# A change to a kernel

A Trainium2 kernel in Tile. Each change is traced through the code before it is run; then its result is given, and at the end why.

## The inputs

From the reference program:

~~~python
D_MODEL = 2048
BATCH = 1
SEQ = 256
DEPTH = 1
A_HEADS = 4
A_DK = 256
A_DV = 512
B_HEADS = 16
B_DK = 128
B_DV = 128
CONV_K = 5
CHUNK = 64
N_BRANCH = 2
D_FF = -(-8 * D_MODEL // (3 * 256)) * 256
EPS = 1e-6
ADA_SCALE = 0.5
A_QK = A_HEADS * A_DK
A_V = A_HEADS * A_DV
B_QKV = 2 * B_HEADS * B_DK + B_HEADS * B_DV
B_V = B_HEADS * B_DV
IN_SIZES = (
    A_QK,
    A_QK,
    A_V,
    A_V,
    2 * A_HEADS,
    2 * A_HEADS,
    B_QKV,
    B_V,
    2 * B_HEADS,
    2 * B_HEADS,
    N_BRANCH * D_MODEL,
)
IN_SPLITS = tuple(int(s) for s in np.cumsum(IN_SIZES)[:-1])
D_IN = int(sum(IN_SIZES))
kernel_name = 'hybrid_mlstm_gdn_bidir_block'
_drawn_inputs = setup_inputs
def setup_inputs(seed: int = 0) -> dict:
    key = jax.random.key(seed)
    ks = jax.random.split(key, 24)
    f32 = jnp.float32
    nrm = lambda k, shape, s: jax.random.normal(k, shape, f32) * s
    gain = lambda k, shape: 1.0 + 0.02 * jax.random.normal(k, shape, f32)
    dt = jnp.exp(jax.random.uniform(ks[10], (DEPTH, 2, B_HEADS), f32, np.log(1e-3), np.log(1e-1)))
    return {
        'x': nrm(ks[0], (BATCH, SEQ, D_MODEL), 1.0),
        'c': nrm(ks[1], (BATCH, D_MODEL), 1.0),
        'ada_w': nrm(ks[2], (DEPTH, D_MODEL, 6 * D_MODEL), ADA_SCALE * D_MODEL ** -0.5),
        'ada_b': nrm(ks[3], (DEPTH, 6 * D_MODEL), 0.02),
        'norm_mix_w': gain(ks[4], (DEPTH, D_MODEL)),
        'w_in': nrm(ks[5], (DEPTH, D_MODEL, D_IN), D_MODEL ** -0.5),
        'mlstm_b_i': nrm(ks[6], (DEPTH, 2, A_HEADS), 0.1),
        'mlstm_b_f': jnp.linspace(3.0, 6.0, A_HEADS, dtype=f32) + nrm(ks[7], (DEPTH, 2, A_HEADS), 0.1),
        'mlstm_norm_w': gain(ks[8], (DEPTH, A_V)),
        'gdn_conv_w': nrm(ks[9], (DEPTH, CONV_K, B_QKV), CONV_K ** -0.5),
        'gdn_A_log': jnp.log(jax.random.uniform(ks[11], (DEPTH, 2, B_HEADS), f32, 1.0, 16.0)),
        'gdn_dt_bias': dt + jnp.log(-jnp.expm1(-dt)),
        'gdn_norm_w': gain(ks[12], (DEPTH, B_V)),
        'w_branch_a': nrm(ks[13], (DEPTH, A_V, D_MODEL), A_V ** -0.5),
        'w_branch_b': nrm(ks[14], (DEPTH, B_V, D_MODEL), B_V ** -0.5),
        'w_out': nrm(ks[15], (DEPTH, D_MODEL, D_MODEL), D_MODEL ** -0.5),
        'norm_ffn_w': gain(ks[16], (DEPTH, D_MODEL)),
        'w_gate_up': nrm(ks[17], (DEPTH, D_MODEL, 2 * D_FF), D_MODEL ** -0.5),
        'w_down': nrm(ks[18], (DEPTH, D_FF, D_MODEL), D_FF ** -0.5),
        'norm_final_w': gain(ks[19], (D_MODEL,)),
    }
def setup_inputs(seed=0):
    import zlib
    import numpy as np
    out = dict(_drawn_inputs(seed))
    spreads = {}
    factors = {'norm_mix_w': 8.0,
     'mlstm_b_i': 8.0,
     'mlstm_norm_w': 8.0,
     'gdn_A_log': 3.093,
     'gdn_norm_w': 8.0,
     'norm_ffn_w': 8.0,
     'norm_final_w': 2.913}
    for name, (base, spread) in spreads.items():
        noise = np.random.default_rng([zlib.crc32(name.encode()), seed]).standard_normal(out[name].shape)
        drawn = base * np.exp(spread * noise) if base else spread * noise
        out[name] = __import__('jax').numpy.asarray(drawn.astype(out[name].dtype))
    for name, factor in factors.items():
        out[name] = (out[name] * factor).astype(out[name].dtype)
    return out
~~~

## The kernel

This version passes the check below. Parts that the changes do not touch are left out, as marked.

~~~python
from contextlib import ExitStack
import numpy as np
import concourse.bass as bass
import concourse.tile as tile
from concourse import mybir
from concourse._compat import with_exitstack
F32 = mybir.dt.float32
F32R = mybir.dt.float32r
AF = mybir.ActivationFunctionType
ALU = mybir.AluOpType
PSUM = bass.MemoryType.PSUM
P = 128
T = 256
D = 2048
KB = D // P
EPS = 1e-6
NH_A, DK_A, DV_A = 4, 256, 512
NH_B, DK_B = 16, 128
# ... lines 19 to 21 left out
GRP = 4
N0 = 4 + 3 * GRP
# ... lines 24 to 33 left out
CS_ID = 128
# ... lines 35 to 42 left out
def hybrid_block(ctx: ExitStack, tc: tile.TileContext, xr, nfr, crow, pk_d, cst_d, ada2, ada4, win0, winb, wint, wba, wbb, wo, wgu, wd, out, dbg=None):
    nc = tc.nc
    V, S, G, PE = nc.vector, nc.scalar, nc.gpsimd, nc.tensor
    def pool(stack, name, bufs=1, **kw):
# ... lines 47 to 49 left out
    rows_p = pool(ctx, "rows")
# ... lines 51 to 55 left out
    def big(p, dt, name):
        return p.tile([P, KB, T], dt, tag="b16", name=name)
    def order(ins, yes=True):
        return tc.keep_in_program_order(ins) if yes else ins
    def gps(name):
        return g_ps.tile([P, 512], F32, tag="g", name=name)
    row_c = crp.tile([P, D + 2], F32, name="crow")
# ... lines 63 to 65 left out
    c1 = st.tile([1, D], F32, tag="raw", bufs=3, name="c1")
    S.dma_start(c1, crow.unsqueeze(0))
    S.dma_start(cst[:, CS_ID : CS_ID + P], cst_d[:, CS_ID : CS_ID + P])
    pkn = cp.tile([P, KB], F32, name="pkn")
    S.dma_start(pkn, pk_d[:, PK_NMIX : PK_NFFN])
    S.dma_start(cst[:, CS_SGN:], cst_d[:, CS_SGN:])
    ident = cst[:, CS_ID : CS_ID + P]
# ... lines 73 to 78 left out
    mods = cp.tile([P, 2, 2, KB], F32R, name="mods")
    epsc = cp.tile([P, 1], F32, name="epsc")
    V.memset(epsc, EPS)
    mod = cp.tile([P, 64], F32, name="mod")
    V.memset(row_c[:, D:], 1.0)
# ... lines 84 to 88 left out
    def ask():
        part, b = unasked.pop(0)
        home = homes.pop(0)
        raw = home.tile([P, D], F32, tag="ada", name=f"ada{part}_{b}")
        order(nc.sync.dma_start(raw, ada4[part - 2, b]))
        asked.append([part, b, raw, home, 0])
    def add():
        part, b, raw, home, _ = asked.pop(0)
        homes.append(home)
        c = (part - 2) * KB + b
        order(V.scalar_tensor_tensor(raw, raw, 1.0, row_c[:, :D], ALU.mult, ALU.mult, accum_out=mod[:, c : c + 1]))
        if b == KB - 1:
            c, o = slice((part - 2) * KB, (part - 1) * KB), PK_ADAB + part * KB
            V.tensor_tensor(mod[:, c], mod[:, c], pk[:, o : o + KB], ALU.add)
    def ada_parts(*parts):
        unasked.extend((part, b) for part in parts for b in range(KB))
    def raw_tile(shape, name):
        return st.tile(shape, F32, tag="raw", bufs=3, name=name)
    behind = []
    def settle(keep=0, only=None):
        now = [f for f in behind if only is None or f.__name__ == only]
        for f in now[: len(now) - keep]:
            behind.remove(f)
# ... lines 112 to 118 stand in the diff
                ask()
            add()
            n -= 1
    def pump():
        count[0] += 1
        for a in asked:
            a[-1] += 1
        if every[0] and count[0] % every[0] == 0:
            owed[0] = 1
        more = bool(unasked and every[0] and homes)
        if asked and owed[0] and asked[0][-1] > 2 and not held[0]:
            owed[0] = 0
            add()
        if more:
            ask()
    def fjob(name, src, done):
        ps = acc_ps.tile([P, 512], F32, tag="acc", name=f"acc_{name}")
        o = ps[:, :T]
        raw = raw_tile([P, KB, P], f"raw_{name}")
        nc.sync.dma_start(raw, src)
        for k0 in range(0, KB, 8):
            wh = st.tile([P, 8, P], F32R, tag="wh", bufs=3, name=f"wh_{name}_{k0}")
# ... lines 141 to 147 stand in the diff
                PE.matmul(o, wh[:, k], woven(hl[:, kk]), start=False, stop=False)
                PE.matmul(o, wl[:, k], woven(hh[:, kk]), start=False, stop=kk == KB - 1)
            pump()
            if k0:
                done(o.rearrange("p (c h) -> p h c", h=2))
            yield True
    def woven(a, n=2):
        return a.rearrange("p (h c) -> p c h", h=n)
    def tjob(name, chunks, xh, xl, done, early=0, by_token=None, steps=1, late=2, lead=None, parts=((0, slice(0, 512)), (1, slice(0, 512)))):
        raws = {}
        def halves(u, k0):
            if u not in raws:
                raws[u] = raw_tile([P, 4, 512], f"raw_{name}_{u}")
                nc.sync.dma_start(raws[u], chunks[u])
            home = lead if lead and not u else st
            wh = home.tile([P, 2, 512], F32R, tag="wh", bufs=2 if home is lead else 3, name=f"wh_{name}_{u}_{k0}")
# ... lines 164 to 170 stand in the diff
        for i, q in enumerate(todo[:early]):
            made.append(halves(*q))
            if steps > 1 or i == early - 1:
                yield True
        ps = [acc_ps.tile([P, 512], F32, tag="acc", name=f"acc_{name}_{t}") for t in range(2)]
        last = 4 * len(chunks) - 1
        if by_token:
            ends, todo = todo[-late:], todo[:-late]
        if lead:
            for t in range(2):
                for k in range(4):
                    hi, lo = (woven(a[:, k % 2]) for a in made[k // 2])
# ... lines 183 to 191 stand in the diff
        for n, (u, k0) in enumerate(todo):
            wh, wl = made.pop(0) if made else halves(u, k0)
            for k in range(2):
                kk = 4 * u + k0 + k
                for t in range(2):
                    c = slice(t * P, (t + 1) * P)
                    order(PE.matmul(ps[t], xh[:, kk, c], woven(wh[:, k]), start=kk == 0, stop=False), early and steps > 1)
                    PE.matmul(ps[t], xl[:, kk, c], woven(wh[:, k]), start=False, stop=False)
                    PE.matmul(ps[t], xh[:, kk, c], woven(wl[:, k]), start=False, stop=kk == last)
            pump()
            if k0:
                if u == len(chunks) - 1:
                    done(ps)
            yield True
            if early and steps > 1:
                if n + early < len(todo):
                    made.append(halves(*todo[n + early]))
                yield True
        if by_token:
            w = [halves(*q) for q in ends]
            by_token()
            for i, (t, part) in enumerate(parts):
# ... lines 214 to 217 left out
                for k in range(2 * late):
                    kk = last + 1 - 2 * late + k
                    wh, wl = (woven(a[:, k % 2])[:, part.start // 2 : part.stop // 2] for a in w[k // 2])
                    PE.matmul(o, xh[:, kk, c], wh, start=i == 2 and not k, stop=False)
                    PE.matmul(o, xl[:, kk, c], wh, start=False, stop=False)
                    PE.matmul(o, xh[:, kk, c], wl, start=False, stop=kk == last)
# ... lines 224 to 226 left out
        for _ in job:
            pass
    fills = []
    def fill(n=1):
        while n and fills:
            if next(fills[0], None):
                n -= 1
            else:
                fills.pop(0)
    def split(hi, lo, v):
        S.activation(hi, v, AF.Copy)
        V.tensor_tensor(lo, v, hi.bitcast(F32), ALU.subtract)
    bT = cp.tile([P, 2, 32], F32, name="bT")
    eT = cp.tile([P, 2, 2, 8], F32, name="eT")
    mT = cp.tile([P, 2, 2, 8], F32, name="mT")
    alpha_d = tc.dram_tile([2, NH_B, T], F32, name="alpha_d")
    mal_d = tc.dram_tile([2, NH_A, T], F32, name="mal_d")
    kq_d = [tc.dram_tile([4, P, T], F32, name=f"kq_d{h}") for h in range(NH_A)]
    v_d = [tc.dram_tile([P, 2, 512], F32, name=f"v_d{h}") for h in range(NH_A)]
    o_d = [tc.dram_tile([P, 2, 512], F32, name=f"o_d{h}") for h in range(NH_A)]
    ma_d = [tc.dram_tile([P, 2, 512], F32, name=f"ma_d{g}") for g in range(4)]
# ... lines 248 to 254 stand in the diff
    fr = pool(sf, "fr", side="right")
    Dm = cst[:, CS_D : CS_D + 384]
    heads, parts = {}, {}
    npad = [0]
    NB = 6
    NP_ = 4
    pads = []
    for i in range(NP_):
        pd = fr.tile([P, T + 4], F32, name=f"pad{i}")
        G.memset(pd, 0.0)
        pads.append(pd)
    als = {}
    def decay_load(h):
        al = als[h] = fr.tile([P, 2, T + 8], F32, tag="al", bufs=2, name=f"al{h}")
        order(G.memset(al[:, :, 0:8], 0.0))
        order(G.dma_start(al[:, :, 8:], alpha_d[:, h].partition_broadcast(P)))
    def gdn_conv(h, j, ps, pin=False):
# ... lines 272 to 282 left out
        if ps is not None:
            S.activation(pd[:, 2 : T + 2].rearrange("p (h c) -> p h c", h=2), ps, AF.Copy)
        settle(1)
        cv = fr.tile([P, T], F32, tag="cv", bufs=2, name=f"cv{h}_{j}")
        S.activation(cv, pd[:, 2 : T + 2], AF.Copy, scale=w[2])
        for i in (0, 1, 3, 4):
            order(V.scalar_tensor_tensor(cv, pd[:, i : i + T], w[i], cv, ALU.mult, ALU.add), pin)
# ... lines 290 to 302 left out
    def keep_f(dst, name):
        def done(ps):
            ev = evp.tile([P, T], F32, tag="evf", bufs=2, name=f"ev_{name}")
            S.activation(ev.rearrange("p (h c) -> p h c", h=2), ps, AF.Copy)
            S.dma_start(dst, ev)
        return done
    def z_job(g, early=0):
# ... lines 310 to 313 left out
        return tjob(f"z{g}", [wint[g, u] for u in range(4)], hh, hl, done, early)
    def b_job(h, j):
        return fjob(f"b{h}_{j}", winb[3 * (h - GRP) + j], lambda ps: gdn_conv(h, j, ps))
    def a_qk(h, j):
        return fjob(f"a{h}_{j}", winb[36 + 4 * h + j], keep_f(kq_d[h][j], f"a{h}_{j}"))
    def a_vo(i, h):
        return tjob(
            f"{'vo'[i]}{h}", [wint[4 + 4 * i + h, u] for u in range(4)], hh, hl,
            keep((v_d, o_d)[i][h], (AF.Copy, AF.Sigmoid)[i], f"{'vo'[i]}{h}"),
# ... lines 323 to 331 left out
    def evict(o):
        if o <= 3 * GRP:
            S.activation(pads[(o - 1) % NP_][:, 2 : T + 2], first[o], AF.Copy)
    def gates(w0, zz, first):
        evict(1)
        order(V.tensor_scalar(zz, first[0], pk[:, PK_GB : PK_GB + 1], sgn, ALU.add, ALU.mult))
# ... lines 338 to 341 left out
        order(S.activation(u, u, AF.Exp, scale=-1.0))
# ... lines 343 to 347 left out
        order(V.tensor_scalar(den, u, 2.0, None, ALU.add))
# ... lines 349 to 351 left out
        G.memset(tr, 0.0)
# ... lines 353 to 362 left out
        for c in (15, 13, 11, 9):
            V.scalar_tensor_tensor(poly, poly, 2.0 / c, s2, ALU.add, ALU.mult)
# ... lines 365 to 367 left out
        for c in (7, 5, 3):
            V.scalar_tensor_tensor(poly, poly, 2.0 / c, s2, ALU.add, ALU.mult)
        V.scalar_tensor_tensor(poly, poly, 2.0, u, ALU.add, ALU.mult)
        sp = w0.tile([P, T], F32, name="sp")
        V.scalar_tensor_tensor(sp, zz, 0.0, poly, ALU.max, ALU.add)
        V.tensor_scalar(sp, sp, ea, -1.0, ALU.mult, ALU.mult)
        def factors():
            order(S.activation(s2[32:64], sp[32:64], AF.Exp))
            G.dma_start(alpha_d.rearrange("d h t -> (d h) t"), s2[32:64])
# ... lines 377 to 382 left out
        G.memset(mm[64:72], 0.0)
        R = slice(64, 72)
        V.tensor_tensor_scan(mm[R, 0, 1:], fi[R], zz[R], 0.0, ALU.add, ALU.max)
        V.tensor_tensor_scan(mm[R, 1, 0:T][:, ::-1], fi[R, ::-1], zz[R, ::-1], 0.0, ALU.add, ALU.max)
        ex = w0.tile([P, 2, 3, T], F32, name="ex")
        for v, (cur, prev) in enumerate(((mm[R, 0, 1:], mm[R, 0, 0:T]), (mm[R, 1, 0:T], mm[R, 1, 1:]))):
            V.tensor_tensor(ex[R, v, 0], fi[R], prev, ALU.add)
            V.tensor_tensor(ex[R, v, 0], ex[R, v, 0], cur, ALU.subtract)
            V.tensor_scalar(ex[R, v, 1], cur, -1.0, None, ALU.mult)
            V.tensor_tensor(ex[R, v, 2], zz[R], cur, ALU.subtract)
            yield
        def weights():
            order(S.activation(ex[R], ex[R], AF.Exp))
            for v in range(2):
                r0 = 64 + 4 * v
                G.dma_start(mal_d[v], ex[r0 : r0 + 4, v, 0])
# ... lines 399 to 403 left out
        ev0 = w0.tile([P, D + 2], F32, tag="ra", bufs=5, name="ev0")
        for j in range(3):
            S.activation(ev0[:, j * T : (j + 1) * T], first[13 + j], AF.Copy)
# ... lines 407 to 409 left out
        ptr = gps("ptr")
        for v in range(2):
            for t in range(2):
                c0 = (v * 2 + t) * P
                PE.transpose(ptr[:, c0 : c0 + P], tr[:, v, t * P : (t + 1) * P], ident)
# ... lines 415 to 420 left out
    with ExitStack() as s0:
        w0 = pool(s0, "w0")
        x = w0.tile([P, KB, T], F32, name="x")
        ss = w0.tile([P, 2], F32, name="ssx")
        rows = w0.tile([P, T], F32, name="rows")
        xt = []
        for t in range(2):
            xt.append(w0.tile([P, D + 2], F32, tag="ra", bufs=5, name=f"xt{t}"))
            order(nc.sync.dma_start(xt[t][:, :D], xr[:, t]))
        junk = hl.rearrange("p b t -> p (b t)")
        c_row(0)
        order(S.activation(junk[:, :D], xt[0][:, :D], AF.Square, accum_out=ss[:, 0:1]))
# ... lines 433 to 435 left out
        order(S.activation(ss, ss, AF.Sqrt, bias=epsc, scale=1.0 / D))
        def spans(b):
            return (slice(0, 1024), slice(1024, D + 2)) if b == KB - 1 else (slice(0, D + 2),)
        def loads(b):
            ra = [w0.tile([P, D + 2], F32, tag="ra", bufs=5, name=f"ra{b}_{i}") for i in range(2)]
            raw = st.tile([P, N0, P], F32, tag="raw", bufs=3, name=f"raw0_{b}")
# ... lines 442 to 444 left out
            n = 4 if b == KB - 1 else N0
            for o in range(0, N0, n):
                order(nc.sync.dma_start(raw[:, o : o + n], win0[b, :, o : o + n]))
            return ra, raw
        def scale(b, ra):
# ... lines 450 to 452 left out
        def summed(b, rows, f, m):
            cs = spans(b)
            for i, c in enumerate(cs):
                order(V.scalar_tensor_tensor(rows[:, c], rows[:, c], f, row_c[:, c], ALU.mult, ALU.mult, accum_out=m[:, i : i + 1]))
            if len(cs) > 1:
                order(V.tensor_tensor(m[:, 0:1], m[:, 0:1], m[:, 1:2], ALU.add))
        def spread(b):
            order(V.tensor_tensor(x[:, b], x[:, b], rows, ALU.mult))
        ra, raw = loads(0)
        m2 = scale(0, ra)
        order(V.reciprocal(ss, ss))
        dg = w0.tile([P, T], F32, name="dgx")
        for t in range(2):
            order(V.tensor_scalar(dg[:, t * P : (t + 1) * P], ident, ss[:, t : t + 1], None, ALU.mult))
        summed(0, ra[1], 1.0, m2[:, 1])
        for b2 in range(KB // 2):
            px = gps(f"pxx{b2}")
            for e in range(2):
                for t in range(2):
                    order(PE.transpose(px[:, e * T + t * P : e * T + (t + 1) * P], xt[t][:, (2 * b2 + e) * P : (2 * b2 + e + 1) * P], ident))
            order(S.activation(x[:, 2 * b2 : 2 * b2 + 2], px.rearrange("p (e t) -> p e t", e=2), AF.Copy))
        prow = acc_ps.tile([P, 512], F32, tag="acc", name="prow")
        order(PE.matmul(prow[:, :T], ones, dg, start=True, stop=True))
        order(S.activation(rows, prow[:, :T], AF.Copy))
        order(S.activation(w0.tile([P, 1], F32, name="warm"), ones1, AF.Exp))
        banks = [acc_ps.tile([P, 512], F32, tag="acc", name=f"first{i}") for i in range(4)]
        banks += [gps(f"first{i}") for i in range(4, 8)]
# ... lines 480 to 483 left out
        for b in range(KB):
            if b:
                ra, raw = loads(b)
                m2 = scale(b, ra)
# ... lines 488 to 491 left out
            order(S.activation(x[:, b], x[:, b], AF.Identity, scale=m2[:, 0, 0:1], bias=m2[:, 1, 0:1]))
            order(S.activation(hh[:, b], x[:, b], AF.Copy))
            if b < KB - 1:
                spread(b + 1)
            for bb in ((b - 1,) if b < KB - 1 else (b - 1, b)):
                if bb >= 0:
                    order(V.tensor_tensor(hl[:, bb], x[:, bb], hh[:, bb].bitcast(F32), ALU.subtract))
            for o in range(N0 if b < KB - 1 else 4):
                PE.matmul(
                    first[o], raw[:, o], x[:, b], start=b == 0 and o % 2 == 0, stop=b == KB - 1 and o % 2 == 1
                )
        wh = [st.tile([P, 8, P], F32R, tag="wh", bufs=3, name=f"wh_first{i}") for i in range(2)]
        wl = [st.tile([P, 8, P], F32R, tag="wl", bufs=3, name=f"wl_first{i}") for i in range(2)]
        for o0 in range(4, N0, 4):
            w = [a[o0 // 8][:, o0 % 8 : o0 % 8 + 4] for a in (wh, wl)]
            order(S.activation(w[0], raw[:, o0 : o0 + 4], AF.Copy))
            order(V.tensor_tensor(w[1], raw[:, o0 : o0 + 4], w[0].bitcast(F32), ALU.subtract))
            for o in range(o0, o0 + 4):
                PE.matmul(first[o], w[0][:, o - o0], hh[:, KB - 1], start=False, stop=False)
                PE.matmul(first[o], w[0][:, o - o0], hl[:, KB - 1], start=False, stop=False)
                PE.matmul(first[o], w[1][:, o - o0], hh[:, KB - 1], start=False, stop=o % 2 == 1)
# ... lines 513 to 515 left out
        next(opened)
        silu = behind.pop()
        zj = z_job(0, 2)
        next(zj)
# ... lines 520 to 522 left out
        for i, _ in enumerate(opened):
            fill(2 if i in (2, 3, 4, 6, 8, 9, 10) else 1)
# ... lines 525 to 532 left out
    for a in ccs + [X, UL]:
        G.memset(a, 0.0)
    uus = {}
    def gdn_phase1(h):
# ... lines 537 to 540 left out
        def decay():
            af, ab = al[:, 0, 8:], al[:, 1, 8:]
            for o, a, m in (
                (dec[:, 0, 0:256], af, Dm[:, 128:384]),
                (dec[:, 0, 256:384], af[:, P:], ident),
                (dec[:, 1, 0:256][:, ::-1], ab[:, ::-1], Dm[:, 0:256][:, ::-1]),
                (dec[:, 1, 256:384][:, ::-1], ab[:, 0:P][:, ::-1], ident[:, ::-1]),
            ):
                order(V.tensor_tensor_scan(o, a, m, 0.0, ALU.mult, ALU.add), not h)
# ... lines 550 to 553 left out
        S.activation(kh, kq, AF.Copy)
        V.tensor_tensor(kl, kq, kh.bitcast(F32), ALU.subtract)
        sq = fr.tile([P, 2, T], F32, tag="sqkq", bufs=1, name=f"sqkq{h}")
        S.activation(sq, kq, AF.Square)
        vps = gps(f"vps{h}")
        for t in range(2):
            PE.transpose(vps[:, t * P : (t + 1) * P], vf[:, t * P : (t + 1) * P], ident)
        for c in range(4):
            PE.matmul(
                vps[:, 256 + c : 257 + c], sq[:, c // 2, (c % 2) * P : (c % 2 + 1) * P], ones1, start=True, stop=True
# ... lines 564 to 571 left out
        S.activation(nn[:, 0:4], vps[:, 256:260], AF.Sqrt, bias=epsc)
# ... lines 573 to 580 left out
        for t in range(2):
            S.activation(vv[:, t], vps[:, t * P : (t + 1) * P], AF.Copy, scale=nn[:, t : t + 1])
# ... lines 583 to 585 left out
        at = bk.tile([P, 2, 384], F32, tag="at", bufs=NB, name=f"at{h}")
        for t in range(2):
            ks = gps(f"ks{h}_{t}")
# ... lines 589 to 599 left out
            if t == 0:
                V.tensor_tensor(gg[:, 0], kk[:, P:], dec[:, 0, P:256], ALU.mult)
                V.tensor_tensor(at[:, 0, 0:256], qk, dec[:, 0, 0:256], ALU.mult)
                V.tensor_tensor(at[:, 1, 256:384], qk[:, 0:P], dec[:, 1, 256:384], ALU.mult)
            else:
                V.tensor_tensor(gg[:, 1], kk[:, 0:P], dec[:, 1, 0:P], ALU.mult)
                V.tensor_tensor(at[:, 0, 256:384], qk[:, P:], dec[:, 0, 256:384], ALU.mult)
                V.tensor_tensor(at[:, 1, 0:256], qk, dec[:, 1, 0:256], ALU.mult)
        V.transpose(mi[:, 2:4].rearrange("p t c -> p (t c)"), mb.rearrange("p t c -> p (t c)"))
        g, hl_ = divmod(h, GRP)
        if g not in uus:
            uus[g] = bk.tile([64, 32, 32], F32, tag="uu", bufs=1, name=f"uu{g}")
        inst = inst_d[g][16 * hl_ : 16 * hl_ + 16]
        for b in range(4):
            order(G.dma_start(
                inst[4 * b : 4 * b + 4].rearrange("x j i -> j x i"), mi[32 * b : 32 * b + 32, :, 32 * b : 32 * b + 32]
            ), b)
# ... lines 617 to 623 stand in the diff
        def corners():
            for b in range(4):
                r0, c0 = 32 * b, 32 * (b ^ 1)
                order(S.activation(cc[r0 : r0 + 32, 0, :, c0 : c0 + 32], (mb if b % 2 else mi)[r0 : r0 + 32, 0:2, c0 : c0 + 32], AF.Copy))
            for b in range(2):
                r0, c0 = 64 * b, 64 * (b ^ 1)
                order(S.activation(cc[r0 : r0 + 64, 1, :, c0 : c0 + 64], (mb if b else mi)[r0 : r0 + 64, 0:2, c0 : c0 + 64], AF.Copy))
        behind.append(corners)
        heads[h] = (cc, gg, at, vv, r4, sg3)
        yield
# ... lines 634 to 644 stand in the diff
            order(V.tensor_tensor(
                t3,
                uu[:, 0:i, i : i + 1].broadcast_to([64, i, w]),
                uu[:, i : i + 1, i + 1 :].broadcast_to([64, i, w]),
                ALU.mult,
            ))
# ... lines 651 to 665 stand in the diff
        def mix(dst, a, ca, b, cb):
            order(V.tensor_scalar(dst, b, cb, None, ALU.mult))
            order(V.scalar_tensor_tensor(dst, a, ca, dst, ALU.mult, ALU.add))
        mix(R[:, 0], Ft, even, Bt, odd)
        mix(R[:, 1], B_, even, F_, odd)
        yield
        for i, ab in enumerate(((Ft, Bt), (B_, F_))):
            for b in range(4):
                r = slice(32 * b, 32 * b + 32)
                order(S.activation(X[r, i, :, b % 2], ab[b // 2][r], AF.Copy))
            yield
        for i, a in enumerate((F_, B_)):
            for b in range(4):
                r = slice(32 * b, 32 * b + 32)
                if i:
                    order(V.tensor_copy(UL[r, i, :, r], a[r]))
                else:
                    order(S.activation(UL[r, i, :, r], a[r], AF.Copy))
            yield
    def gdn_phase2(g, p):
# ... lines 686 to 691 left out
        p1 = gps(f"p1_{g}_{p}")
# ... lines 693 to 701 left out
        p2 = gps(f"p2_{g}_{p}")
# ... lines 703 to 707 left out
        S.activation(X4[32:64, 1, :, hs, 0], m4(E_[32:64]), AF.Copy)
        S.activation(X4[64:96, 1, :, hs, 1], m4(E_[64:96]), AF.Copy)
        S.activation(X4[32:64, 0, :, hs, 0], m4(Et[0:32]), AF.Copy)
        S.activation(X4[64:96, 0, :, hs, 1], m4(Et[96:128]), AF.Copy)
        yield
        p3 = gps(f"p3_{g}_{p}")
# ... lines 714 to 721 left out
        for b in range(4):
            c = 32 * (b ^ 1)
            S.activation(UL4[32 * b : 32 * b + 32, b % 2, :, hs, c : c + 32], m4(E_[32 * b : 32 * b + 32]), AF.Copy)
        yield
        p4 = gps(f"p4_{g}_{p}")
        for i, (t, e) in enumerate(te):
            PE.matmul(p4[:, i * 64 : (i + 1) * 64], pt1[:, i], X[:, 1, 4 * t + 2 * p + e], start=True, stop=True)
        S.activation(UL4[0:64, 0, :, hs, 64:128], m4(p4[0:64, 0 : 2 * P]), AF.Copy)
# ... lines 730 to 734 left out
        def apply(name, rhs, t0, t1):
            ps = pair4(gps(f"{name}_{g}_{p}"))
# ... lines 737 to 739 left out
            for e in range(2):
                sg3 = hd[e][5]
                S.activation(z[:, e, t0], ps[:, e, 0], AF.Copy, scale=sg3[:, t0, 0:1])
                S.activation(z[:, e, 2 + t1], ps[:, e, 1], AF.Copy, scale=sg3[:, t1, 1:2])
        apply("pa", lambda e: hd[e][3], 0, 1)
        yield
        pb = pair4(gps(f"pb_{g}_{p}"))
        for e in range(2):
            for i in range(2):
                PE.matmul(pb[:, e, i], hd[e][1][:, i], z[:, e, 3 * i], start=True, stop=True)
            V.tensor_tensor(r[:, e], hd[e][3][:, ::-1], pb[:, e], ALU.subtract)
# ... lines 751 to 753 left out
        po2 = gps(f"po_{g}_{p}")
        px = gps(f"px_{g}_{p}")
        for e in range(2):
            at, zz_ = hd[e][2], z[:, e]
            po = po2[:, 2 * e * P : 2 * (e + 1) * P]
            PE.matmul(po[:, 0:P], at[:, 0, 0:P], zz_[:, 0], start=True, stop=False)
            PE.matmul(po[:, 0:P], at[:, 1, 256:384], zz_[:, 2], start=False, stop=False)
            PE.matmul(po[:, 0:P], at[:, 1, 0:P], zz_[:, 3], start=False, stop=True)
            PE.matmul(po[:, P : 2 * P], at[:, 0, P:256], zz_[:, 0], start=True, stop=False)
            PE.matmul(po[:, P : 2 * P], at[:, 0, 256:384], zz_[:, 1], start=False, stop=False)
            PE.matmul(po[:, P : 2 * P], at[:, 1, P:256], zz_[:, 3], start=False, stop=True)
# ... lines 765 to 767 left out
        for e, on in enumerate(ons):
            h, hl_ = 4 * g + 2 * p + e, 2 * p + e
            for t in range(2):
                PE.transpose(px[:, (2 * e + t) * P : (2 * e + t + 1) * P], on[:, t], ident)
        for e in range(2):
            h, hl_ = 4 * g + 2 * p + e, 2 * p + e
            obt = obp.tile([P, T], F32, tag="obt", bufs=2, name=f"obt{h}")
            S.activation(obt, px[:, e * T : (e + 1) * T], AF.Copy, scale=pk[:, PK_GNW + h : PK_GNW + h + 1])
            S.dma_start(ob_d[g][hl_], obt)
        yield
    def gdn_norm(g, p, po2, rqs):
# ... lines 779 to 787 left out
        def scaled():
            order(S.activation(so[:, 1], so[:, 1], AF.Sqrt, bias=epsc, scale=1.0 / (DK_B * DK_B)))
# ... lines 790 to 799 left out
    def steps(*gens):
        gens = list(gens)
        while gens:
            gens = [g for g in gens if next(g, "end") != "end"]
            if gens:
                yield
    def drive(gen, n=2):
        for _ in gen:
            fill(n)
    def stream(h0):
        todo = []
        def piece():
            for q in list(todo):
                q[0] -= 1
                if not q[0]:
                    todo.remove(q)
                    next(heads1[q[1]])
        for h in range(h0, min(h0 + 2, NH_B)):
# ... lines 818 to 822 left out
        while todo:
            fill(1)
            piece()
            yield True
        while True:
            fill(1)
            yield True
    mq, sq_ = {}, ExitStack()
    def o_load(g, home):
        o4 = home.tile([P, 4, T], F32, tag="o4", bufs=2 if g else 1, name=f"o4_{g}")
        G.dma_start(o4, ob_d[g].rearrange("h p t -> p h t"))
        return o4
    def mlstm(h):
        mp, load = mq["pool"], G
# ... lines 837 to 844 left out
        order(V.tensor_tensor_scan(dec[:, 0, 0:256], af, Dm[:, 128:384], 0.0, ALU.mult, ALU.add))
        order(V.tensor_tensor_scan(dec[:, 0, 256:384], af[:, P:], ident, 0.0, ALU.mult, ALU.add))
        order(V.tensor_tensor_scan(dec[:, 1, 0:256][:, ::-1], ab[:, ::-1], Dm[:, 0:256][:, ::-1], 0.0, ALU.mult, ALU.add))
        order(V.tensor_tensor_scan(
            dec[:, 1, 256:384][:, ::-1], ab[:, 0:P][:, ::-1], ident[:, ::-1], 0.0, ALU.mult, ALU.add
        ))
        psc = gps(f"psc{h}")
# ... lines 852 to 870 left out
        G.dma_start(so, o_d[h])
# ... lines 872 to 877 left out
        pd_ = gps(f"pden{h}")
# ... lines 879 to 887 left out
        sq = ml.tile([P, DV_A], F32, tag="sqh", bufs=2, name=f"sqh{h}")
        ss = ml.tile([P, 2], F32, tag="ssh", bufs=2, name=f"ssh{h}")
        yield
        for t in range(2):
            pn = []
            for d in range(2):
                ph = gps(f"ph{h}_{t}_{d}")
# ... lines 895 to 898 left out
            order(S.activation(hs[:, t], pn[0], AF.Copy, scale=dn[:, t, 0:1]), h < 2)
            order(V.scalar_tensor_tensor(hs[:, t], pn[1], dn[:, t, 1:2], hs[:, t], ALU.mult, ALU.add), h < 2)
            order(S.activation(sq, hs[:, t], AF.Square, accum_out=ss[:, t : t + 1]), h < 2)
            yield
        S.activation(ss, ss, AF.Sqrt, bias=epsc, scale=1.0 / DV_A)
# ... lines 904 to 907 left out
        for e2 in range(2):
            px = gps(f"pxa{h}_{e2}")
            for e in range(2):
                f = 2 * e2 + e
                for t in range(2):
                    PE.transpose(px[:, e * T + t * P : e * T + (t + 1) * P], hs[:, t, f * P : (f + 1) * P], ident)
                b = 4 * h + f
                c = pk[:, PK_MNW + b : PK_MNW + b + 1]
                pe_ = px[:, e * T : (e + 1) * T]
                S.activation(hah[:, b], pe_, AF.Copy, scale=c)
                V.scalar_tensor_tensor(hal[:, b], pe_, c, hah[:, b].bitcast(F32), ALU.mult, ALU.subtract)
        yield
    heads1 = {h: gdn_phase1(h) for h in range(NH_B)}
    after = (0, 1, 2, 1, 2, 2, 2, 2, 4, 0)
    last = (0, 1, 2, 1, 2, 2, 1, 1, 3, 0)
    second = (0, 2, 2, 1, 2, 2, 2, 2, 3, 0)
    for pair in ((0, 1), (2, 3)):
        for h in pair:
            if h >= 2:
                for j in range(3):
                    gdn_conv(h, j, None)
                fill(2)
        for n, _ in enumerate(steps(*(heads1[h] for h in pair))):
            fill(3 + n)
    ada_parts(2, 3, 4)
    def invert(g):
# ... lines 934 to 948 stand in the diff
        if g == 3:
            settle()
            sf.close()
            mq["pool"] = pool(sq_, "mq", side="right")
            first2 = [mlstm(h) for h in range(2)]
            for c in first2:
                next(c)
            o4s = [o_load(0, mq["pool"])]
# ... lines 957 to 965 stand in the diff
                    next(blocks, None)
# ... lines 967 to 973 stand in the diff
            if g < 3:
                while 4 * g + 2 * p + 5 not in heads:
                    next(pieces)
        if g < 3:
            fills.insert(0, z_job(g + 1))
            every[0] = owed[0] = 0
            invert(g + 1)
    settle()
    sx.close()
    sm_ = ExitStack()
    pool(sc, "edgeC").tile([P, 56], F32, name="edgeC")
    bigC = pool(sc, "bigC", 2)
    gtp = pool(sc, "gtp")
    ml = pool(sm_, "ml")
    obh, obl = big(bigC, F32R, "obh"), big(bigC, F32R, "obl")
    def o_split(g, o4):
        order(S.activation(obh[:, 4 * g : 4 * g + 4], o4, AF.Copy))
        order(V.tensor_tensor(obl[:, 4 * g : 4 * g + 4], o4, obh[:, 4 * g : 4 * g + 4].bitcast(F32), ALU.subtract))
# ... lines 992 to 1002 left out
    def y_a(g):
        gt = gtp.tile([P, 2, 512], F32, tag="gt", bufs=2, name=f"gta{g}")
        nc.sync.dma_start(gt, ma_d[g])
        def done(ps):
            c = slice(g * 512, (g + 1) * 512)
            for t in range(2):
                V.tensor_tensor(gt[:, t], gt[:, t], ps[t], ALU.mult)
                V.tensor_tensor(mg[:, t, c], mg[:, t, c], gt[:, t], ALU.add)
        return tjob(f"ya{g}", [wba[g, u] for u in range(4)], hah, hal, done)
    def merged(g, mgh, mgl):
        for e2 in range(2):
            px = gps(f"pxm{g}_{e2}")
            for e in range(2):
                f = 2 * e2 + e
                for t in range(2):
                    PE.transpose(
                        px[:, e * T + t * P : e * T + (t + 1) * P], mg[:, t, g * 512 + f * P : g * 512 + (f + 1) * P], ident
                    )
            b = 4 * g + 2 * e2
            split(mgh[:, b : b + 2], mgl[:, b : b + 2], px.rearrange("p (e t) -> p e t", e=2))
# ... lines 1023 to 1029 left out
    fill(1)
    next(cores)
    fill(2)
    next(cores)
    for g in range(2):
        o_split(g, o4s[g])
        o4s.append(o_load(g + 2, ml))
        if not g:
            next(cores)
    o_split(2, o4s[2])
    fill(1000)
# ... lines 1041 to 1047 left out
    mg = mgp.tile([P, 2, D], F32, name="mg")
    mq["pool"] = pool(sm_, "mr")
    fills[:] = [y_bs()]
    fill(3)
    o_split(3, o4s[3])
    fill(2)
# ... lines 1054 to 1056 left out
    fill(1000)
# ... lines 1058 to 1063 left out
    gm = sr.tile([P, D], F32, name="gm")
    dgs = {}
    def row_diag(part, g, rp):
        ms = mods[:, part == 5]
        if not g:
            m = mod[:, (part - 2) * KB : (part - 1) * KB]
            V.tensor_copy(ms[:, 0], m)
            V.tensor_tensor(ms[:, 1], m, ms[:, 0].bitcast(F32), ALU.subtract)
        dg = dgs[part, g] = rp.tile([P, 2, 4, P], F32R, tag="dg", bufs=2, name=f"dg{part}_{g}")
        for i in range(2):
            V.tensor_tensor(
                dg[:, i], ident.unsqueeze(1).broadcast_to([P, 4, P]),
                ms[:, i, 4 * g : 4 * g + 4].bitcast(F32).unsqueeze(2).broadcast_to([P, 4, P]), ALU.mult,
            )
    def row_spread(part, g, dst):
        pr = gps(f"row{part}_{g}")
# ... lines 1080 to 1082 left out
        S.activation(woven(dst[:, g * 512 : (g + 1) * 512]), pr.rearrange("p (c h) -> p c h", h=2), AF.Copy)
    for g in range(4):
        for i, _ in enumerate(y_a(g)):
# ... lines 1086 to 1095 left out
    for _ in range(2):
        next(o_first)
# ... lines 1098 to 1102 left out
    x1 = xp.tile([P, 2, D], F32, name="x1")
    S.dma_start(x1, xr)
    def residual(t, g, ps, gate, ss, rp, hold=False, part=slice(0, 512), acc=None, new=slice(0, 512), between=None):
# ... lines 1106 to 1111 left out
        order(V.tensor_tensor(x1[:, t, c], x1[:, t, c], tm[:, part], ALU.add), hold)
        order(S.activation(tm[:, new], x1[:, t, n], AF.Square, accum_out=ss[:, t, g : g + 1] if acc is None else acc), hold)
    def root():
        order(S.activation(rs1[:, 2:3], ones1, AF.Sqrt))
    def means(ss, rs):
        order(V.tensor_reduce(rs[:, 3:5], ss[:, :, 0:3], mybir.AxisListType.X, ALU.add))
        order(V.tensor_scalar(rs[:, 3:5], rs[:, 3:5], 1.0 / D, EPS, ALU.mult, ALU.add))
    def token_root(rs, t, part=None):
        order(S.activation(rs[:, t : t + 1], rs[:, part or 5 + t :][:, :1], AF.Sqrt, bias=rs[:, 3 + t : 4 + t], scale=1.0 / D))
# ... lines 1121 to 1123 left out
    rs1 = xp.tile([P, 8], F32, name="rs1")
    sgs, later, xns, hfs = {}, {}, {}, {}
# ... lines 1126 to 1136 left out
    def gate(j):
        return tjob(f"gt{j}", [wgu[j, 0, u] for u in range(4)], Late("h"), Late("l"), gate_done(j), 0 if j else 2, steps=2, lead=None if j else xq)
    affn = xp.tile([P, KB], F32, name="affn")
    sh = ExitStack()
    hp = pool(sh, "hp", side="right")
    hfh = hp.tile([P, KB, T], F32R, name="hfh")
    hfl = hp.tile([P, KB, T], F32R, name="hfl")
    later.update(pool=hp, h=hfh, l=hfl)
    sl = ExitStack()
    xq = pool(sl, "xq", side="right")
    gt0 = gate(0)
    scaling = {}
    def normed(q, t, parts, eng):
        if q not in xns:
            xns[q] = hp.tile([P, 2, 512], F32, tag="sg", bufs=2, name=f"xn{q}")
        o, i = xns[q][:, t, parts], x1[:, t, q * 512 + parts.start : q * 512 + parts.stop]
        if eng is G:
            G.tensor_scalar(o, i, ss1[:, t, 3:4], None, ALU.mult)
        elif eng is V:
            order(V.tensor_scalar(o, i, rs1[:, t : t + 1], None, ALU.mult))
        else:
# ... lines 1158 to 1178 stand in the diff
    def last_o(t, ps, part):
        sq = rs1[:, 5 + t : 6 + t]
        if not t:
            residual(0, 3, ps, gm, ss1, wp, True, acc=sq)
            token_root(rs1, 0)
        elif part == left:
            def first_tile():
                token_rstd(rs1, 0)
                normed(0, 0, right, V)
                normed(0, 0, left, S)
            residual(1, 3, ps, gm, ss1, wp, True, acc=sq, new=left, between=first_tile)
            share(0)
# ... lines 1191 to 1209 stand in the diff
        means(ss1, rs1)
    def done_o(g, *a):
        if g == 3:
            last_o(*a)
        else:
            for t, ps in enumerate(a[0]):
                residual(t, g, ps, gm, ss1, wp)
    for g in range(4):
        if g == 3:
            root()
        for i, _ in enumerate(o_job(g, front_o if g == 3 else None) if g else o_first, 0 if g else 2):
            if g == 3 and i in (2, 4):
                next(gt0)
            if g == 3 and i == 3:
# ... lines 1224 to 1226 left out
                V.scalar_tensor_tensor(
                    affn, mod[:, 2 * KB : 3 * KB], 1.0, pk[:, PK_NFFN : PK_NFFN + KB], ALU.add, ALU.mult
                )
    if dbg is not None and "x1" in dbg:
        G.dma_start(dbg["x1"], x1)
# ... lines 1232 to 1235 left out
    def block(b):
        px = gps(f"pxn{b}")
        for t in range(2):
            f = b % 4 * P
            order(PE.transpose(px[:, t * P : (t + 1) * P], xns[b // 4][:, t, f : f + P], ident))
        hfs[b] = hp.tile([P, T], F32, tag="hf", bufs=2, name=f"hf{b}")
        f, m = affn[:, b : b + 1], mod[:, KB + b : KB + b + 1]
        def scaled():
            if b % 2 and b > 2:
                order(S.activation(hfs[b], px[:, 0:T], AF.Identity, scale=f, bias=m))
            else:
                order(V.tensor_scalar(hfs[b], px[:, 0:T], f, m, ALU.mult, ALU.add))
        def high():
            if b % 2 and b > 2:
                order(S.activation(hfh[:, b], hfs[b], AF.Copy))
            else:
                order(S.activation(hfh[:, b], px[:, 0:T], AF.Identity, scale=f, bias=m))
        return scaled, high
    def low(b):
        order(V.tensor_tensor(hfl[:, b], hfs.pop(b), hfh[:, b].bitcast(F32), ALU.subtract))
    def pair(b, split):
        (s0, h0), (s1, h1) = block(b), block(b + 1)
        s0()
        split()
        h0()
        s1()
        h1()
        low(b)
        low(b + 1)
# ... lines 1265 to 1273 stand in the diff
    pair(6, lambda: next(gt0))
    for t in range(2):
        normed(2, t, whole, G)
    for b in range(6, KB, 2):
        next(gt0)
        if b + 2 < KB:
            pair(b + 2, lambda: next(gt0))
        else:
            next(gt0)
        if b % 4 == 0 and b < 12:
            for t in range(2):
                normed(b // 4 + 1, t, slice(0, 512), G)
    next(gt0)
    sl.close()
# ... lines 1288 to 1292 left out
    for j in range(FB // 4):
        run(gate(j) if j else gt0)
        sg = sgs.pop(j)
        run(tjob(f"up{j}", [wgu[j, 1, u] for u in range(4)], hfh, hfl,
                 lambda ps: [V.tensor_tensor(sg[:, t], sg[:, t], ps[t], ALU.mult) for t in range(2)]))
        for e2 in range(2):
            px = gps(f"pxf{j}_{e2}")
            for e in range(2):
                f = 2 * e2 + e
                for t in range(2):
                    PE.transpose(px[:, e * T + t * P : e * T + (t + 1) * P], sg[:, t, f * P : (f + 1) * P], ident)
            b = 4 * j + 2 * e2
            split(ffh[:, b : b + 2], ffl[:, b : b + 2], px.rearrange("p (e t) -> p e t", e=2))
    sh.close()
    dp = pool(ctx, "dp", side="right")
    gf = dp.tile([P, D], F32, name="gf")
    nf = dp.tile([P, D], F32, name="nf")
# ... lines 1310 to 1316 left out
    def finish(t):
# ... lines 1318 to 1320 left out
        for g in (2, 0, 3, 1):
# ... lines 1322 to 1326 left out
            else:
                order(S.activation(o, o, AF.Copy, scale=r))
# ... lines 1329 to 1347 left out
def _blocks(w, nb, kb=KB):
# ... lines 1349 to 1357 left out
def _arrays(x, c, ada_w, ada_b, norm_mix_w, w_in, mlstm_b_i, mlstm_b_f, mlstm_norm_w, gdn_conv_w,
# ... lines 1359 to 1385 left out
    for h in range(NH_B):
# ... lines 1387 to 1390 left out
    gate = np.zeros((D, P), np.float32)
# ... lines 1392 to 1398 left out
    adaT = ada_w[0].T.reshape(6, KB, P, D)
    bias = np.zeros((2, KB, P, 2), np.float32)
    bias[:, :, :, 0] = ada_b[0].reshape(6, KB, P)[1::-1]
    bias[0, :, :, 1] = 1.0
    gu = w_gate_up[0].reshape(4, 4, P, 2, KD, 512).transpose(4, 3, 0, 2, 1, 5)
    return {
        "xr": np.ascontiguousarray(x[0].reshape(2, P, D).transpose(1, 0, 2)),
# ... lines 1406 to 1409 left out
        "ada2": np.ascontiguousarray(np.concatenate([adaT[1::-1], bias], 3).transpose(1, 2, 0, 3)),
# ... lines 1411 to 1420 left out
def kernel(**inputs):
# ... lines 1422 to 1428 left out
    args.append(nc.dram_tensor("outT", (P, 2, D), F32, kind="ExternalOutput").ap())
# ... lines 1430 to 1433 left out
    return np.ascontiguousarray(o.transpose(1, 0, 2).reshape(T, D))[None]
~~~

## The check

Each version is built for the chip and then run in the instruction-level simulator with its race detector on. The run must end, and the outputs must be finite and agree with the reference within bounds. A version can fail by a data race, a semaphore race, a deadlock, NaN or inf, wrong values, a read of memory that it has not written, or a refusal by the build. The simulator fills memory that was never written with NaN and refuses most reads of bytes that still belong to an earlier tile. Tile gives a tile its slot at its first write; tiles of one tag take their slots in the order in which the code first writes them, while other ready work may be reordered; a deadlock over slots is found when the kernel is built.

## Change 1, to the kernel above

~~~diff
--- before.py
+++ after.py
@@ -112,7 +112,6 @@
             f()
     count, every = [0], [0]
     owed, held = [0], [False]
-    beside = [False]
     def sums(n=1):
         while n and (unasked or asked):
             if not asked:
@@ -141,7 +140,7 @@
             wl = st.tile([P, 8, P], F32R, tag="wl", bufs=3, name=f"wl_{name}_{k0}")
             S.activation(wh, raw[:, k0 : k0 + 8], AF.Copy)
             settle()
-            order(V.tensor_tensor(wl, raw[:, k0 : k0 + 8], wh.bitcast(F32), ALU.subtract), beside[0])
+            V.tensor_tensor(wl, raw[:, k0 : k0 + 8], wh.bitcast(F32), ALU.subtract)
             for k in range(8):
                 kk = k0 + k
                 PE.matmul(o, wh[:, k], woven(hh[:, kk]), start=kk == 0, stop=False)
@@ -164,7 +163,7 @@
             wl = home.tile([P, 2, 512], F32R, tag="wl", bufs=2 if home is lead else 3, name=f"wl_{name}_{u}_{k0}")
             order(S.activation(wh, raws[u][:, k0 : k0 + 2], AF.Copy), early)
             settle()
-            order(V.tensor_tensor(wl, raws[u][:, k0 : k0 + 2], wh.bitcast(F32), ALU.subtract), early or beside[0])
+            order(V.tensor_tensor(wl, raws[u][:, k0 : k0 + 2], wh.bitcast(F32), ALU.subtract), early)
             return wh, wl
         todo = [(u, k0) for u in range(len(chunks)) for k0 in (0, 2)]
         made = []
@@ -183,9 +182,9 @@
                     c = slice(t * P, (t + 1) * P)
                     for a, w in ((xh, hi), (xh, lo), (xl, hi)):
                         order(PE.matmul(ps[t], a[:, k, c], w, start=not k and w is hi and a is xh, stop=False))
-                    if k % 2:
+                    if k % 2 or k > t + 1:
                         yield True
-                        if t:
+                        if k % 2 and t:
                             made.append(halves(*todo[k // 2 + 2]))
                             yield True
             todo, made = todo[2:], made[2:]
@@ -248,7 +247,7 @@
     mb_d = [tc.dram_tile([P, 2, 512], F32, name=f"mb_d{g}") for g in range(4)]
     ob_d = [tc.dram_tile([4, P, T], F32, name=f"ob_d{g}") for g in range(4)]
     inst_d = [tc.dram_tile([64, 32, 32], F32, name=f"inst_d{g}") for g in range(NH_B // GRP)]
-    inv_d = [tc.dram_tile([64, 32, 32], F32, name=f"inv_d{g}") for g in range(NH_B // GRP)]
+    inv_d = [tc.dram_tile([32, 4, 16, 32], F32, name=f"inv_d{g}") for g in range(NH_B // GRP)]
     hh = big(bigA, F32R, "hh")
     hl = big(bigA, F32R, "hl")
     evp = pool(sa, "evp", side="right")
@@ -617,7 +616,7 @@
         final = hl_ == GRP - 1
         if h + 2 < NH_B and not final:
             decay_load(h + 2)
-        order(G.dma_start(uus[g][hl_::GRP], inst))
+        order(G.dma_start(uus[g][16 * hl_ : 16 * hl_ + 16], inst))
         if h + 2 < NH_B and final:
             decay_load(h + 2)
         cc = ccs[h % NB]
@@ -634,11 +633,13 @@
     def gdn_invert(g):
         uu = uus.pop(g)
         tmp = bk.tile([64, 256], F32, tag="utmp", bufs=1, name=f"utmp{g}")
+        inv = inv_d[g].rearrange("j b (x h) i -> h (b x) j i", h=GRP)
         def store(rows):
-            G.dma_start(inv_d[g][:, rows], uu[:, rows])
+            for e in range(GRP):
+                G.dma_start(inv[e, :, rows], uu[16 * e : 16 * e + 16, rows])
         yield
         order(V.memset(uu.rearrange("p j i -> p (j i)")[:, ::33], 1.0))
-        size, each, chunk = 0, *((200, 765) if g else (125, 580))
+        size = 0
         for i in range(30, 0, -1):
             w = 31 - i
             t3 = tmp[:, 0 : i * w].rearrange("p (j c) -> p j c", j=i)
@@ -651,15 +652,15 @@
             order(V.tensor_tensor(uu[:, 0:i, i + 1 :], uu[:, 0:i, i + 1 :], t3, ALU.add))
             if i == 16:
                 store(slice(16, 32))
-            size += i * w + each
-            if size > chunk:
-                size = size - chunk if g else 0
+            size += i * w + 125
+            if size > 580:
+                size = 0
                 yield
         store(slice(0, 16))
     def gdn_blocks(g):
         cg = bk.tile([P, 2, 512], F32, tag="uu", bufs=1, name=f"cg{g}")
         for b in range(4):
-            G.dma_start(cg[32 * b : 32 * b + 32, 0], inv_d[g][16 * b : 16 * b + 16].rearrange("x j i -> j x i"))
+            G.dma_start(cg[32 * b : 32 * b + 32, 0], inv_d[g][:, b].rearrange("j x i -> j (x i)"))
         yield
         order(V.transpose(cg[:, 1], cg[:, 0]))
         F_, Bt, Ft, B_ = (cg[:, i // 2, (i % 2) * 256 : (i % 2 + 1) * 256].rearrange("p (m c) -> p m c", m=8) for i in range(4))
@@ -934,15 +935,13 @@
         gen = gdn_invert(g)
         next(gen)
         fill(4 if g else 6)
-        beside[0] = g > 0
         for _ in gen:
             fill(1)
-        beside[0] = False
     invert(0)
     for g in range(4):
         blocks = gdn_blocks(g)
         next(blocks)
-        fill(5 if g else 8)
+        fill(7 if g else 8)
         next(blocks)
         fill(1)
         pairs = [gdn_phase2(g, p) for p in range(2)]
@@ -957,9 +956,6 @@
         every[0] = 1
         for p in range(2):
             pieces = stream(4 * g + 2 * p + 4)
-            ahead = not g and p
-            if ahead:
-                next(pieces)
             for n in range(1, 10):
                 held[0] = n < 4
                 if p == 0:
@@ -967,7 +963,7 @@
                 next(pairs[p], None)
                 if g == 3 and n == (8, 4)[p]:
                     next(first2[p])
-                for _ in range(last[n] if g == 3 else second[n] - (ahead and n == 8) if p else after[n]):
+                for _ in range(last[n] if g == 3 else second[n] if p else after[n]):
                     next(pieces)
             for _ in pairs[p]:
                 pass
@@ -1158,21 +1154,23 @@
             order(S.activation(o, i, AF.Copy, scale=rs1[:, t : t + 1]))
     left, right, whole = slice(0, 256), slice(256, 512), slice(0, 512)
     def turned(t):
-        px = gps(f"pxn_{t}")
+        px = [gps(f"pxn_{t}_{i}") for i in range(2)]
+        at = [px[b // 3][:, b % 3 * P : (b % 3 + 1) * P] for b in range(4)]
         for b in range(4):
-            order(PE.transpose(px[:, b * P : (b + 1) * P], xns[0][:, t, b * P : (b + 1) * P], ident))
-        scaling[t] = px, xq.tile([P, 4, P], F32, tag="hf4", bufs=1, name=f"hf4_{t}")
-    def factors_of(b):
-        return affn[:, b : b + 1], mod[:, KB + b : KB + b + 1]
+            order(PE.transpose(at[b], xns[0][:, t, b * P : (b + 1) * P], ident))
+        scaling[t] = at, xq.tile([P, 4, P], F32, tag="hf4", bufs=1, name=f"hf4_{t}")
+    def block1(t, b):
+        f, m = affn[:, b : b + 1], mod[:, KB + b : KB + b + 1]
+        at, hf = scaling[t]
+        if b == 3:
+            order(S.activation(hf[:, b], at[b], AF.Identity, scale=f, bias=m))
+        else:
+            order(V.tensor_scalar(hf[:, b], at[b], f, m, ALU.mult, ALU.add))
     def high1(t, b):
-        f, m = factors_of(b)
-        order(S.activation(hfh[:, b, t * P : (t + 1) * P], scaling[t][0][:, b * P : (b + 1) * P], AF.Identity, scale=f, bias=m))
+        order(S.activation(hfh[:, b, t * P : (t + 1) * P], scaling[t][1][:, b], AF.Copy))
     def low1(t, b):
-        f, m = factors_of(b)
-        px, hf = scaling[t]
         c = slice(t * P, (t + 1) * P)
-        order(V.tensor_scalar(hf[:, b], px[:, b * P : (b + 1) * P], f, m, ALU.mult, ALU.add))
-        order(V.tensor_tensor(hfl[:, b, c], hf[:, b], hfh[:, b, c].bitcast(F32), ALU.subtract))
+        order(V.tensor_tensor(hfl[:, b, c], scaling[t][1][:, b], hfh[:, b, c].bitcast(F32), ALU.subtract))
     def share(t):
         order(S.activation(ss1[:, t, 3:4], rs1[:, t : t + 1], AF.Copy))
         normed(1, t, whole, G)
@@ -1191,19 +1189,23 @@
         else:
             turned(0)
             def first_block():
+                order(V.scalar_tensor_tensor(rs1[:, 4:5], sq, 1.0 / D, rs1[:, 4:5], ALU.mult, ALU.add))
+                block1(0, 0)
                 high1(0, 0)
-                low1(0, 0)
-                order(V.scalar_tensor_tensor(rs1[:, 4:5], sq, 1.0 / D, rs1[:, 4:5], ALU.mult, ALU.add))
-                high1(0, 1)
-                high1(0, 2)
             residual(1, 3, ps, gm, ss1, wp, True, part, rs1[:, 7:8], part, first_block)
+            low1(0, 0)
             token_root(rs1, 1, 7)
-            high1(0, 3)
-            low1(0, 1)
-            low1(0, 2)
+            block1(0, 1)
+            high1(0, 1)
+            block1(0, 2)
             token_rstd(rs1, 1)
             normed(0, 1, right, V)
             normed(0, 1, left, S)
+            low1(0, 1)
+            high1(0, 2)
+            block1(0, 3)
+            high1(0, 3)
+            low1(0, 2)
             share(1)
             low1(0, 3)
     def front_o():
@@ -1265,9 +1267,13 @@
     next(gt0)
     next(gt0)
     turned(1)
+    next(gt0)
     for b in range(4):
+        block1(1, b)
         high1(1, b)
-        low1(1, b)
+        if b:
+            low1(1, b - 1)
+    low1(1, 3)
     next(gt0)
     pair(4, lambda: next(gt0))
     next(gt0)
~~~

### Trace

1. Hunks in order.
   - `beside` is dropped, so the `wl` subtractions in `fjob` and `tjob` (V, tags `raw`, `wh`, `wl`) lose a program-order pin.
   - The `lead` loop of `tjob` yields more often.
   - `inv_d` becomes `[32, 4, 16, 32]`.
   - `uus[g]` is filled at partitions `16*hl_ : 16*hl_+16` instead of `hl_::GRP`.
   - `gdn_invert` stores through a rearranged view with four DMAs per call, and its yield rule is one constant pair.
   - `gdn_blocks` loads `inv_d[g][:, b]`.
   - `fill(5)` becomes `fill(7)`, and the `ahead` piece is dropped.
   - `turned` uses two `g` banks. `block1` writes `hf`, `high1` copies `hf`, and `low1` subtracts.
   - `last_o` and the later loop are reordered, with one more `next(gt0)`.

2. `beside`. Its definition, both uses and both assignments in `invert` all go. In `fjob`, `wl` is still written after `wh` and read by the matmuls that follow. These are data dependencies that Tile tracks with semaphores. Do fewer pins open a cycle over the three `wl` slots? Tiles of one tag are first written in code order, and each `wl` reader is emitted after its writer, at once or later from `made` or, with `by_token`, from `w`. During `invert(0)` the flag was false anyway. No cycle appears.

3. Inversion layout, write side. `inst` holds 16 rows indexed 4*b + x, from `inst[4 * b : 4 * b + 4]`. The old partition was hl_ + 4*(4b+x) = 16b + 4x + hl_. The new one is 16*hl_ + 4b + x. Heads 0..3 cover 0..15, 16..31, 32..47 and 48..63, so all 64 partitions are written before `gdn_invert` reads them. The elimination works inside each partition, so a permutation of partitions changes nothing in it.

4. Store view. `inv_d[g]` has strides j 2048, b 512, (x h) 32, i 1. Splitting with h=4 gives x stride 128 and h stride 32. Can `(b x)` merge when h has left the middle? b's stride 512 equals 4 times x's stride 128, so q = 4b + x has one stride 128 and count 16. `inv` is [4, 16, 32, 32]. `inv[e, :, rows]` is [16, 16, 32], and so is `uu[16 * e : 16 * e + 16, rows]`. For e=0, partition 5 (b=1, x=1) goes to b=1, slot 4. For e=3, partition 63 is q=15, going to b=3, slot 15. The source partition is dim 0 alone, as the Trainium skill's SBUF page demands, and the last dim is contiguous, 32 fp32.

5. Load side. `inv_d[g][:, b]` is [32, 16, 32] with strides 2048, 32, 1, and `(x i)` merges to 512 contiguous elements. The target `cg[32 * b : 32 * b + 32, 0]` is [32, 512]. Slot 4x+h is the place the old index 16b+4x+h had inside its block of 16, so `cg` holds the same values. All 32 rows are stored: `store(slice(16, 32))` at i=16 and `store(slice(0, 16))` at the end. After i=16 only rows below 16 change, so the early store is final. Can a load pass a store? The skill's DMA page says one queue does not order two DMAs; the order comes from Tile's tracked DRAM-tile dependency and its wait. Eight stores precede the four loads in the code. The eight stores write disjoint bytes.

6. Yield counts of `gdn_invert`. With each=125 and reset above 580, yields come after i = 27, 24, 22, 20, 18, 16, 14, 12, 10, 8, 5, 2: twelve. The old g>0 rule carried the remainder: 4960 + 30*200 = 10960, over 765, is 14. Two fewer fills there, and `fill(7)` gives two more. The total is kept, and `fill` ends harmlessly on an empty list anyway.

7. `ahead`. The old code took one piece early at g=0, p=1 and one fewer at n=8, so the total is unchanged. Head 6 uses `ccs[0]` and the seventh `at` of six. Its first writes follow the `for n in range(1, 10)` loop for p=0, which emits the last reads of heads 0 and 1. The later start moves the reuse away from danger. The `while ... not in heads` loop still completes heads 6 and 7 before group 1 is inverted.

8. `gt0`'s yields. The two early halves take the two calls at i in (2, 4). Then t=0 yields at k=1 (odd), k=2 (2 > 1) and k=3: three calls where there were two. For t=1, k=2 is not above 2, so the yields stay at k=1 and k=3, each with a second one after `made.append`. Exactly one call is added, after `turned(1)`. The calls now run t=0 k=0,1; then k=2; `turned(1)`; then k=3; the t=1 blocks; then t=1 k=0,1; and inside `pair(4, ...)` the first append. Does a t=1 matmul come before its `hfh`? No: it comes after `low1(1, 3)`. Does t=0 k=3 have its operands? `high1(0, 3)` and `low1(0, 3)` are emitted in `last_o`, earlier.

9. `turned`. b=0,1,2 go to `px[0]` columns 0, 128, 256 (1536 bytes); b=3 goes to `px[1]` columns 0..127. Each stays in its 2 KiB bank. V reads `px[0]` and S reads `px[1]`, so the PSUM page's collision rule for two engines on one bank × quadrant is not touched by the pair, and Tile serialises same-bank accesses within a tensor in any case.

10. Enough `g` slots? `first4..7` are live at once, so there are at least four. `turned(1)` needs two and `pair(4)` two more. All readers of `pxn_0_*` are emitted before `turned(1)`, and those of `pxn_1_*` before block 4. No ordered instruction needs a slot whose release comes later in the code.

11. `block1`, `high1`, `low1` at t=0. Emission is block1 0, high1 0, low1 0; block1 1, high1 1; block1 2; low1 1; high1 2; block1 3, high1 3; low1 2; low1 3. Each `hf[:, b]` is written before its copy and each `hfh` before its subtraction. `hf4` has bufs=1: `hf4_1` is first written in `block1(1, 0)`, after the last reads of `hf4_0`. At t=1 the loop gives low1 0, 1, 2, and the trailing line gives 3. hf = x*f+m, hfh = its float32r copy, hfl = the difference: the sum still equals hf.

12. `rs1[:, 4:5]`. The accumulation of `sq` moves ahead of `block1(0, 0)` inside `first_block`, still before `token_root(rs1, 1, 7)`. `sq` was written by the left-part residual. `xns[0][:, 1]` is written by both `normed(0, 1, ...)` calls before `turned(1)`. The body of `residual` around `between` is left out; its use is unchanged in kind. Operands are legal: V and S read fp32 PSUM with [P,1] SBUF scalars and write SBUF. `factors_of` has no remaining printed use.

13. Weighing: the riskiest access is the store through `inv`, closed by 512 = 4*128 and by the matching load index. The slot chain of `hf4` and the `gt0` count also close. No printed line yields a fault, so the forecast is a pass; the rest is the unseen lines.

Verdict before the run: it passes the check (chance of passing: 88 in 100).

### Result

The version passed the check. It also gave the right result on a Trainium2 chip.

## Why change 1 passed

A near version read memory that it had not written, or went out of bounds:

~~~text
RuntimeError: Attempt to read data for sbuf tensor mod_93 (id: 15) accessed memory that's uninitialized
~~~

From that version to this one:

~~~diff
--- before.py
+++ after.py
@@ -1161,5 +1161,5 @@
         scaling[t] = at, xq.tile([P, 4, P], F32, tag="hf4", bufs=1, name=f"hf4_{t}")
     def block1(t, b):
-        f, m = affn[:, b : b + 1], mod[:, 3 * KB + b : 3 * KB + b + 1]
+        f, m = affn[:, b : b + 1], mod[:, KB + b : KB + b + 1]
         at, hf = scaling[t]
         if b == 3:
~~~

The easiest place to break is the new `block1`, which now makes the shifted tile that `high1` and `low1` consume. Its shift must come from columns of `mod` already written.

`add` writes part p at `c = (part - 2) * KB + b`. With KB = 16, part 2 fills columns 0 to 15, part 3 fills 16 to 31, part 4 fills 32 to 47 and part 5 fills 48 to 63. `ada_parts(2, 3, 4)` queues only the first three. `mod[:, KB + b : KB + b + 1]` for b = 0 to 3 reads columns 16 to 19, which belong to part 3. The removed `factors_of` and the kept `block` use the same columns.

The near version read `3 * KB + b`, columns 48 to 51, which belong to part 5. Its message names `mod_93` as uninitialized, so part 5 was not yet there. Where part 5 is queued is not printed. Any order between V and S is no help when the column has no writer yet. That rule comes from the check and the message.

The rest holds too. The store and load of `inv_d` agree, since stride 512 equals 4 times 128. Each `hf[:, b]` is written before its copy and its subtraction.

The trace in hindsight. The forecast was right. Steps 3 to 5 decided it for the inversion layout, and steps 8 to 11 for the `gt0` calls, banks and `hf4` order. Recounted: 12 yields against 14, strides 2048, 512, 128 and 32, eight stores and four loads, one added call; all stand. Step 11 took "hf = x*f+m" without asking who writes m, so the columns of `mod` that the near version got wrong were left unchecked. Step 12 rested on the left-out body of `residual`, and step 10 on a lower bound for the `g` slots; the pass settles both for this version.

To carry over. When a rewritten helper reads a slice of a tile filled in parts over time, map its column index to the part that writes it, and check that this part has been queued and finished before the first read.
